# A change to a kernel

A Trainium2 kernel in raw Bass. Each change is traced through the code before it is run; then its result is given, and at the end why.

## The inputs

From the reference program:

~~~python
D_MODEL = 1024
BATCH = 1
SEQ = 256
DEPTH = 2
HEAD_DIM = 64
CONV_CH = 512
CONV_K = 3
FOX_HEADS = 8
FOX_WIDTH = FOX_HEADS * HEAD_DIM
EVEN_IN = 3 * CONV_CH + 3 * FOX_WIDTH + FOX_HEADS
Q_BLOCK = 128
NSA_GROUPS = 4
NSA_HPG = 4
NSA_HEADS = NSA_GROUPS * NSA_HPG
NSA_WIDTH = NSA_HEADS * HEAD_DIM
NSA_KV = NSA_GROUPS * HEAD_DIM
CMP_LEN = 32
CMP_STRIDE = 16
SLC_LEN = 64
SLC_TOPN = 16
WINDOW = 512
SLC_QCHUNK = 16
ODD_IN = NSA_WIDTH + 6 * NSA_KV + 3 * NSA_HEADS
REL_BUCKETS = 32
REL_MAX_DIST = 128
PEER_HEADS = 8
PEER_NKEYS = 128
PEER_EXPERTS = PEER_NKEYS * PEER_NKEYS
PEER_QDIM = 128
PEER_TOPK = 16
PEER_CHUNK = 128
N_EVEN = (DEPTH + 1) // 2
N_ODD = DEPTH // 2
EPS = 1e-6
NEG_INF = -1e30
FORCE_SCORE = 1e6
N_HEADS = D_MODEL // HEAD_DIM
SWA_Q_HEADS = N_HEADS // 2
SWA_KV_HEADS = max(1, SWA_Q_HEADS // 4)
MOBA_HEADS = N_HEADS - SWA_Q_HEADS
SWA_WIDTH = SWA_Q_HEADS * HEAD_DIM
SWA_KV_WIDTH = SWA_KV_HEADS * HEAD_DIM
MOBA_WIDTH = MOBA_HEADS * HEAD_DIM
def setup_inputs(seed=0):
    out = dict(first_inputs(seed))
    for name, value in second_inputs(seed + 1).items():
        if name != "x":
            out[name + "_2"] = value
    return out
def setup_inputs(seed=0):
    import zlib
    import numpy as np
    out = dict(_drawn_inputs(seed))
    spreads = {}
    factors = {'ada_b': 3.166,
     'even_q_g': 8.0,
     'even_k_g': 8.0,
     'odd_b_gate': 48.79,
     'odd_q_g': 8.0,
     'odd_k_g': 8.0,
     'odd_cmp_pos': 4.393,
     'ada_b_2': 2.764,
     'mix_b_in_2': 5.7,
     'attn_sinks_2': 4.736,
     'group_gain_2': 8.207,
     'rel_table': 4.234}
    for name, (base, spread) in spreads.items():
        noise = np.random.default_rng([zlib.crc32(name.encode()), seed]).standard_normal(out[name].shape)
        drawn = base * np.exp(spread * noise) if base else spread * noise
        out[name] = jnp.asarray(drawn.astype(out[name].dtype))
    for name, factor in factors.items():
        out[name] = (out[name] * factor).astype(out[name].dtype)
    return out
~~~

## The kernel

This version passes the check below. Parts that the changes do not touch are left out, as marked.

~~~python
import math
from contextlib import ExitStack
import numpy as np
import concourse.bass as bass
from concourse import mybir
F32 = mybir.dt.float32
U32 = mybir.dt.uint32
ALU = mybir.AluOpType
ACT = mybir.ActivationFunctionType
AX = mybir.AxisListType
P = 128
S = 256
TT = S // P
D = 1024
KD = D // P
HD = 64
SCALE = HD ** -0.5
EPS = 1e-6
BIG = 1e30
FMAX = 3.0e38
UNIT = 1024
SLOTS = 4
FF = 2816
NF = FF // P
NE = 128
PH = 8
TOPK = 16
NCMP = 15
CMP_LEN = 32
NVEC = 30
TW = 384
_COLS = [("ident", P), ("ones", P), ("bd", P), ("iota", P), ("cmask", TW), ("rowmask", 1),
         ("adab", NVEC * KD), ("c", 2 * KD), ("norm", 4 * KD), ("pre", 6 * KD), ("post", 6 * KD),
         ("convw", 12), ("bf", 1), ("fqg", 1), ("fkg", 1), ("nqg", 1), ("nkg", 3),
         ("pos", 2 * CMP_LEN), ("w2", 2 * P), ("keys", 2 * NE), ("bgate", 48),
         ("mixb", 2 * 13), ("gain", 2 * KD), ("sinks", 2 * 8)]
COL = {}
# ... lines 38 to 41 left out
NPAR = _at
TAB = {"rel": (0, 16), "rel2": (16, 16), "hot": (32, 512), "mask": (544, 512), "mask2": (1056, 512)}
NTAB = 1568
MIX0_UNITS = 1 + 24 + 8
MIX1_UNITS = 12 + 8 + 1 + 8 + 8
PEER_UNITS = 8 + 2 * NE
FFN_UNITS = 3 * NF
HYB_UNITS = 2 + 16 + 8
PHASES = ["mix0", "peer0", "mix1", "peer1", "ffn0", "hyb0", "ffn1", "ffn2", "hyb1", "ffn3"]
_SIZE = {"mix0": MIX0_UNITS, "mix1": MIX1_UNITS, "peer": PEER_UNITS, "ffn": FFN_UNITS, "hyb": HYB_UNITS}
def phase_units(name):
    return _SIZE[name] if name in _SIZE else _SIZE[name[:-1]]
def program(nc, xT, par, tab, vrow, ada, stream, outT, upto=None):
    phases = PHASES[:upto]
    start = {}
    units = 0
    for ph in phases:
        start[ph] = units
        units += phase_units(ph)
    att0 = {"mix0": 0, "mix1": 8, "hyb0": 8 + 48, "hyb1": 8 + 48 + 16}
    pair0 = {"mix0": 0, "mix1": 4, "hyb0": 12, "hyb1": 20}
    bias0 = {"mix1": 0, "hyb0": 4, "hyb1": 8}
    hn0 = {"mix0": 0, "mix1": 8}
    norm_no = {"mix0": 0, "peer0": 1, "mix1": 2, "peer1": 3}
    k = 4
    for ph in PHASES[4:]:
        norm_no[ph] = k
        k += 2
    with ExitStack() as ctx:
        def sb(name, shape, dt=F32):
            return ctx.enter_context(nc.sbuf_tensor(name, shape, dt))
        def sem(name):
            return ctx.enter_context(nc.semaphore(name))
        bias_rows = nc.dram_tensor("bias_rows", (32, P * 512), F32).ap()
        ps = [ctx.enter_context(nc.psum_tensor(f"ps{i}", [P, 512], F32)) for i in range(8)]
# ... lines 77 to 83 left out
        small = sb("small", [P, 64])
        arena = sb("arena", [P, NE, S])
        score = sb("score", [P, TT, 16, NE])
# ... lines 87 to 90 left out
        def cut(n, shape=None):
            a = used[0]
            used[0] += n
            assert used[0] <= NE * S
            return flat[:, a:a + n]
        def pc(name, i=0, n=None):
            a, w = COL[name]
            return prm[:, a + i:a + i + (w - i if n is None else n)]
        ident, ones, bd, iota = pc("ident"), pc("ones"), pc("bd"), pc("iota")
# ... lines 100 to 149 left out
        r_ab = sb("r_ab", [P, 2, NE], U32)
        r_abf = pick[:, 5:7, :]
        r_out = sb("r_out", [P, TT, 3, NE])
        r_outT = sb("r_outT", [P, 3, S])
        r_sum = small[:, 8:16]
        r_rec = small[:, 16:24]
        hot = score[:].rearrange("p a g n -> p (a g n)")[:, 0:2 * 2 * 4 * NE].rearrange(
            "p (b w t n) -> p b w t n", b=2, w=2, t=4)
        pq = eq[:].rearrange("p a b -> p (a b)")[:, 0:2 * S].rearrange("p (a b) -> p a b", a=2)
        passed = sem("passed")
        params_in = sem("params_in")
        loaded = [sem(f"unit_loaded{s}") for s in range(SLOTS)]
        unit_done = sem("unit_done")
        setup_done = sem("setup_done")
# ... lines 164 to 183 left out
        hn_std = sem("hn_std")
# ... lines 185 to 189 left out
        conv_c = sem("conv_c")
        conv_u = sem("conv_u")
# ... lines 192 to 201 left out
        o_done = sem("o_done")
        o_read = sem("o_read")
# ... lines 204 to 217 left out
        gelu_ready = sem("gelu_ready")
        rexp_in = sem("rexp_in")
        rexp_out = sem("rexp_out")
        route_ready = sem("route_ready")
        routeT_ready = sem("routeT_ready")
        routeT_read = sem("routeT_read")
        hot_ready = sem("hot_ready")
        g_ready = sem("g_ready")
        g_read = sem("g_read")
        out_done = sem("out_done")
        def slot_of(unit):
            return ring[:, unit % SLOTS, :].rearrange("p (k n) -> p k n", k=KD)
        def wait_unit(pe, unit, it=0, per=0):
            pe.wait_ge(loaded[unit % SLOTS], it * (per // SLOTS * 16) + 16 * (unit // SLOTS + 1))
        def wait_used(eng, unit, it=0, per=0):
            eng.wait_ge(unit_done, it * per + unit + 1)
        def wait_alone(eng, semaphore, value):
            eng.wait_ge(semaphore, value)
            eng.sem_inc(passed, 1)
        block = ctx.enter_context(nc.Block())
# ... lines 238 to 256 left out
        def _(pe):
            def products(out, unit, rhs, it=0, per=0, m=P, h_from=None):
                w = slot_of(unit)
                wait_unit(pe, unit, it, per)
                for kt in range(KD):
                    if h_from is not None:
                        pe.wait_ge(h_ready, h_from + kt + 1)
                    mm = pe.matmul(out, w[:, kt, 0:m], rhs(kt), start=(kt == 0), stop=(kt == KD - 1))
                mm.then_inc(unit_done, 1)
            def products_t(bank, unit, n=P, it=0, per=0, brow=None):
                w = slot_of(unit)
                wait_unit(pe, unit, it, per)
                for tt in range(TT):
                    out = bank[:, tt * n:(tt + 1) * n]
                    for kt in range(KD):
                        mm = pe.matmul(out, hT[:, kt, tt * P:(tt + 1) * P], w[:, kt, 0:n],
                                       start=(kt == 0), stop=(kt == KD - 1 and brow is None))
                    if brow is not None:
                        mm = pe.matmul(out, ones[0:1, :], brow, start=False, stop=True)
                mm.then_inc(unit_done, 1)
            def sum_squares(no):
                for kt in range(KD):
                    pe.wait_ge(sq_ready, 4 * no + kt // 2 + 1)
                    mm = pe.matmul(ps[0][:, 0:S], ones, sq[:, kt, :], start=(kt == 0), stop=(kt == KD - 1))
                mm.then_inc(ss_ready, 1)
            def head_norm(c, bank=ps[3]):
                pe.wait_ge(hn_sq, c + 1)
                pe.wait_ge(hn_std, c)
                pe.matmul(bank[:, 0:S], bd, hsq, start=True, stop=True).then_inc(hn_ss, 1)
            def scores(g, k, inst):
                pe.wait_ge(neg_ready, g + k + 1)
                h = slice(inst["half"] * HD, inst["half"] * HD + HD)
                bank = ps[4 + k % 2]
                if inst["kind"] == "cmp":
                    for tt in range(TT):
                        mm = pe.matmul(bank[:, tt * NCMP:(tt + 1) * NCMP], inst["q"][h, tt * P:(tt + 1) * P],
                                       inst["k"][h, :], start=True, stop=True)
                else:
                    row = inst.get("row")
                    for tt in range(TT):
                        out = bank[:, 0:P] if tt == 0 else bank[:, P:TW]
                        n = P * (tt + 1)
                        mm = pe.matmul(out, inst["q"][h, tt * P:(tt + 1) * P], inst["k"][h, 0:n],
                                       start=True, stop=row is None)
                        if row is not None:
                            mm = pe.matmul(out, ones[0:1, :], row(n), start=False, stop=True)
                mm.then_inc(s_ready, 1)
            def attend(g, k, inst, ahead=None, before=()):
                bank = ps[6 + k % 2]
                pr, pT = prob[:, k % 2], pt[:, k % 2]
                pe.wait_ge(pn_ready, g + k + 1)
                if inst["kind"] == "cmp":
                    for tt in range(TT):
                        mm = pe.transpose(bank[0:NCMP, tt * P:(tt + 1) * P], pr[:, tt * NCMP:(tt + 1) * NCMP], ident)
                else:
                    for b in range(3):
                        mm = pe.transpose(bank[:, b * P:(b + 1) * P], pr[:, b * P:(b + 1) * P], ident)
                mm.then_inc(t_ready, 1)
                if ahead is not None:
                    scores(g, k + 2, ahead)
                pe.wait_ge(pt_ready, g + k + 1)
                for semaphore, value in before:
                    pe.wait_ge(semaphore, value)
                half = inst["half"]
                out = ps[inst.get("bank", 2) + half][half * HD:half * HD + HD, 0:S]
                begins, ends = inst["begins"], inst["ends"]
                if inst["kind"] == "cmp":
                    mm = pe.matmul(out, inst["v"], pT[0:NCMP, 0:S], start=begins, stop=ends)
                else:
                    pe.matmul(out, inst["v"][0], pT[:, 0:S], start=begins, stop=False)
                    mm = pe.matmul(out[:, P:S], inst["v"][1], pT[:, S:TW], start=False, stop=ends)
                if inst["last"]:
                    mm.then_inc(o_done, 1)
            def output(unit):
                for n in range(KD):
                    products(ps[4 + n // 2][:, (n % 2) * S:(n % 2 + 1) * S], unit + n, lambda kt: oT[:, kt, :])
            def column_sums(bank, sums):
                for n in range(KD):
                    mm = pe.matmul(bank[:, n:n + 1], sums[:, n * P:(n + 1) * P], ones[:, 0:1], start=True, stop=True)
                mm.then_inc(ada_sum, 1)
            def spread(unit, it, per, rhs, first, last):
                w = slot_of(unit)
                wait_unit(pe, unit, it, per)
                for n in range(KD):
                    mm = pe.matmul(ps[4 + n // 2][:, (n % 2) * S:(n % 2 + 1) * S], w[:, n, :], rhs,
                                   start=first and n % 2 == 0, stop=last, skip_group_check=True)
                mm.then_inc(unit_done, 1)
            def mix0(u):
                products(ps[0][0:8, 0:S], u, lambda kt: hT[:, kt, :], m=8, h_from=0)
                u += 1
                pe.wait_ge(logf_ready, 1)
                h = lambda kt: hT[:, kt, :]
                with pe.Fori(0, 2) as i:
                    for e in range(2):
                        v = u + 6 * e
                        r = i * 2 + e
                        pe.wait_ge(conv_c, r)
                        products(ps[0][:, 0:S], v, h, i, 12)
                        pe.wait_ge(conv_u, r)
                        products(ps[1][:, 0:S], v + 1, h, i, 12)
                        pe.wait_ge(o_read, r)
                        head_norm(r * 2)
                        products_t(ps[2], v + 2, P, i, 12)
                        head_norm(r * 2 + 1)
                        pe.wait_ge(hn_out, r * 2 + 2)
                        if e == 0:
                            pe.wait_ge(cum_row, 16)
# ... lines 364 to 369 left out
                        products(ps[1][:, 0:S], v + 4, h, i, 12)
                        pe.wait_ge(v_ready, r + 1)
                        products(ps[2][:, 0:S], v + 5, h, i, 12)
                        attend(r * 2, 0, insts[0], before=((conv_out, r + 1),))
                        attend(r * 2, 1, insts[1])
                u += 24
                pe.wait_ge(o_read, 4)
                output(u)
                pe.wait_ge(ada_acc, 6)
                for a in range(4):
                    column_sums(ps[a], acc4[:, a])
            def mix1(u):
                h = lambda kt: hT[:, kt, :]
# ... lines 383 to 457 left out
            def hyb(ph, l, u):
# ... lines 459 to 492 left out
                u += 15
                pe.wait_ge(o_read, pair0[ph] + 8)
                pe.wait_ge(on_ready, 6 * l + 2)
                for grp in range(2):
# ... lines 497 to 520 left out
            def peer(ph, l, u):
# ... lines 522 to 539 left out
                with pe.Fori(0, NE // 4) as i:
                    for e in range(4):
                        pe.wait_ge(gelu_ready, i * 4 + (NE * l + e + 1))
                        products(ps[e % 2][:, 0:S], u + e, h, i, 4)
                u += NE
                for tt in range(TT):
                    pe.wait_ge(route_ready, TT * l + tt + 1)
                    for w in range(3):
                        mm = pe.transpose(ps[2][:, w * P:(w + 1) * P] if tt == 0 else ps[3][:, w * P:(w + 1) * P],
                                          r_out[:, tt, w, :], ident)
                    mm.then_inc(routeT_ready, 1)
                pe.wait_ge(routeT_read, TT * (l + 1))
                with pe.Fori(0, S // 8) as i:
                    for e in range(2):
                        pe.wait_ge(hot_ready, i * 2 + (S // 4 * l + e + 1))
                        pe.wait_ge(g_read, i * 2 + (S // 4 * l + e + 1))
                        for t in range(4):
                            mm = pe.matmul(ps[2 + e][:, t * NE:(t + 1) * NE], hot[:, e, 0, t, :], hot[:, e, 1, t, :],
                                           start=True, stop=True)
                        mm.then_inc(g_ready, 1)
                pe.wait_ge(g_read, S // 4 * (l + 1) + 2)
                for j in range(4):
                    spread(u + j, 0, 0, arena[:, j, :], j == 0, False)
                done = 4
                if l == 0:
                    with pe.Fori(0, 12) as i:
                        for b in range(2):
# ... lines 567 to 604 left out
        def _(act):
            def norm_in(no, ph):
                i = phases.index(ph)
                for q in range(4):
                    if i:
                        act.wait_ge(x_ready, KD * (i - 1) + 2 * q + 2)
                    nc.scalar.activation(sq[:, 2 * q:2 * q + 2, :], x[:, 2 * q:2 * q + 2, :], ACT.Square).then_inc(sq_ready, 1)
                act.wait_ge(ss_ready, no + 1)
                nc.scalar.activation(stat[:, 0], ps[0][:, 0:S], ACT.Sqrt, bias=eps, scale=1.0 / D).then_inc(std_ready, 1)
            def shift(ph, vec):
                n = norm_no_h[ph]
                for kt in range(KD):
                    act.wait_ge(mid_ready, KD * n + kt + 1)
                    nc.scalar.activation(hT[:, kt, :], hT[:, kt, :], ACT.Identity,
                                         bias=mods[:, vec, kt:kt + 1]).then_inc(h_ready, 1)
            def norm_out(no, unit_last):
                wait_used(act, unit_last)
                for q in range(4):
                    nc.scalar.activation(sq[:, 2 * q:2 * q + 2, :], ps[4 + q][:].rearrange("p (a b) -> p a b", a=2),
                                         ACT.Square).then_inc(sq_ready, 1)
                act.wait_ge(ss_ready, no + 1)
                nc.scalar.activation(stat[:, 0], ps[0][:, 0:S], ACT.Sqrt, bias=eps, scale=1.0 / D).then_inc(std_ready, 1)
            def head_norm(c, bank, n=S, b=0, sums=ps[3]):
                nc.scalar.activation(hsq[:, 0:n], bank[:, 0:n], ACT.Square).then_inc(hn_sq, 1)
                act.wait_ge(hn_ss, c + 1)
                nc.scalar.activation(hstd[:, b, 0:n], sums[:, 0:n], ACT.Sqrt, bias=eps, scale=1.0 / HD).then_inc(hn_std, 1)
            def exps(g, k, inst):
                act.wait_ge(neg_ready, g + k + 3)
                b = k % 2
                n = NCMP if inst["kind"] == "cmp" else None
                for tt in range(TT):
                    cols = slice(tt * NCMP, (tt + 1) * NCMP) if n else (slice(0, P) if tt == 0 else slice(P, TW))
                    a = nc.scalar.activation(prob[:, b, cols], neg[:, b, cols], ACT.Exp, bias=negm[:, b, tt:tt + 1],
                                             scale=-1.0, accum_out=rows[:, b, tt:tt + 1])
                    if inst.get("sink"):
                        a = nc.scalar.activation(sink_e[:, b, tt:tt + 1], nsk[:, inst["half"]:inst["half"] + 1],
                                                 ACT.Exp, bias=negm[:, b, tt:tt + 1], scale=-1.0)
                a.then_inc(exp_ready, 1)
            def turned(g, k, inst):
                act.wait_ge(t_ready, g + k + 1)
                if inst["kind"] == "cmp":
                    c = nc.scalar.copy(pt[0:NCMP, k % 2, 0:S], ps[6 + k % 2][0:NCMP, 0:S])
                else:
                    c = nc.scalar.copy(pt[:, k % 2, :], ps[6 + k % 2][:, 0:TW])
                c.then_inc(pt_ready, 1)
            def attention(g, insts):
                exps(g, 0, insts[0])
                exps(g, 1, insts[1])
                for k, inst in enumerate(insts):
                    turned(g, k, inst)
                    if k + 2 < len(insts):
                        exps(g, k + 2, insts[k + 2])
            def ada_load(n, it=0, per=0, count=4):
                for q in range(n, n + count):
                    if q >= SLOTS or per:
                        act.wait_ge(ada_used, it * per + (q - SLOTS + 1))
                    act.dma_start(adaw[:, q % SLOTS], ada[it * per + q] if per else ada[q]).then_inc(ada_loaded[q % SLOTS], 16)
# ... lines 662 to 719 left out
            def hyb(ph, l, u):
# ... lines 721 to 723 left out
                window = [dict(half=f, kind="full", sink=True) for f in range(2)]
                def pairs(i):
                    g = i * 4 + att0[ph]
                    exps(g, 0, window[0])
                    exps(g, 1, window[1])
                    wait_used(act, u + 2, i, 4)
                    nc.scalar.copy(v_sb[:, 0:2, :], ps[1][:, 0:S].rearrange("p (a b) -> p a b", a=2)).then_inc(v_ready, 1)
                    turned(g, 0, window[0])
                    turned(g, 1, window[1])
                    attention(g + 2, full)
                with act.Fori(0, 3) as i:
                    pairs(i)
                pairs(3)
                act.wait_ge(o_read, pair0[ph] + 8)
                for grp in range(2):
                    nc.scalar.activation(sq[:, 4 * grp:4 * grp + 4, :], oT[:, 4 * grp:4 * grp + 4, :], ACT.Square).then_inc(on_ready, 1)
                act.wait_ge(on_ready, 6 * l + 3)
                for grp in range(2):
                    a = nc.scalar.activation(conv_t[:, grp, :], ps[grp][:, 0:S], ACT.Sqrt, bias=eps, scale=1.0 / 512)
                a.then_inc(on_ready, 1)
            def ffn(no, u):
                with act.Fori(0, NF // 2) as i:
                    for e in range(2):
                        wait_used(act, u + 2 * e, i, 4)
                        nc.scalar.activation(sl[:, e, :], ps[2 * e][:, 0:S], ACT.Silu).then_inc(silu_ready, 1)
            def peer(l, u):
# ... lines 750 to 759 left out
                for tt, (lo, hi) in enumerate(((0, third), (third, 2 * third), (2 * third, NE // 4))):
                    with act.Fori(lo, hi) as i:
                        for e in range(4):
                            wait_used(act, u + e, i, 4)
                            nc.scalar.activation(arena[:, i * 4 + e, :], ps[e % 2][:, 0:S],
                                                 ACT.Gelu_apprx_tanh).then_inc(gelu_ready, 1)
                    if tt < TT:
                        act.wait_ge(rexp_in, TT * l + tt + 1)
                        nc.scalar.activation(r_out[:, tt, 2, :], r_cv[:].rearrange("p g k -> p (g k)"),
                                             ACT.Exp).then_inc(rexp_out, 1)
                if l == 0:
                    act.wait_ge(g_read, S // 4 + 2)
                    ada_load(48)
                    with act.Fori(0, 24 * KD // SLOTS - 1) as i:
                        ada_load(52, i, SLOTS)
            act.wait_ge(params_in, 48)
            act.wait_ge(setup_done, 1)
            nc.scalar.activation(cact, pc("c"), ACT.Silu).then_inc(c_ready, 1)
# ... lines 778 to 799 left out
        def _(dve):
            V = nc.vector
            def norm_in(ph, vec, gain):
                V.scalar_tensor_tensor(out=acol[:], in0=mods[:, vec + 1, :], scalar=1.0, in1=gain, op0=ALU.add, op1=ALU.mult)
                dve.wait_ge(std_ready, norm_no[ph] + 1)
                V.reciprocal(stat[:, 1], stat[:, 0])
                dve.drain()
                for kt in range(KD):
                    V.scalar_tensor_tensor(out=hT[:, kt, :], in0=x[:, kt, :], scalar=acol[:, kt:kt + 1], in1=stat[:, 1],
                                           op0=ALU.mult, op1=ALU.mult).then_inc(mid_ready, 1)
            def y_of(n):
                return ps[4 + n // 2][:, (n % 2) * S:(n % 2 + 1) * S]
            def add_plain(ph, vec):
                wait_used(dve, start[ph] + phase_units(ph) - 1)
                for n in range(KD):
                    V.scalar_tensor_tensor(out=x[:, n, :], in0=y_of(n), scalar=mods[:, vec + 2, n:n + 1], in1=x[:, n, :],
                                           op0=ALU.mult, op1=ALU.add).then_inc(x_ready, 1)
                dve.drain()
            def add_normed(ph, vec, post, factor):
                V.scalar_tensor_tensor(out=acol[:], in0=mods[:, vec + 2, :], scalar=factor, in1=post, op0=ALU.mult, op1=ALU.mult)
                dve.wait_ge(std_ready, norm_no[ph] + 2)
                V.reciprocal(stat[:, 1], stat[:, 0])
                dve.drain()
                for n in range(KD):
                    V.scalar_tensor_tensor(out=gtmp[:, n, :], in0=y_of(n), scalar=acol[:, n:n + 1], in1=stat[:, 1],
                                           op0=ALU.mult, op1=ALU.mult)
                dve.drain()
                for n in range(KD):
                    V.tensor_tensor(out=x[:, n, :], in0=x[:, n, :], in1=gtmp[:, n, :], op=ALU.add).then_inc(x_ready, 1)
                dve.drain()
            def head_norm(c, out, bank, gcol, n=S, b=0):
                dve.drain()
                dve.wait_ge(hn_std, c + 1)
                V.reciprocal(hrec[:, 0:n], hstd[:, b, 0:n])
                dve.drain()
                V.scalar_tensor_tensor(out=out, in0=bank[:, 0:n], scalar=gcol, in1=hrec[:, 0:n],
                                       op0=ALU.mult, op1=ALU.mult).then_inc(hn_out, 1)
            def lowest(g, k, inst):
                wait_alone(dve, s_ready, g + k + 1)
# ... lines 839 to 855 left out
            def normalize(g, k, inst):
                b = k % 2
                dve.wait_ge(exp_ready, g + k + 1)
                if "sink" in inst:
                    V.tensor_tensor(out=rows[:, b, :], in0=rows[:, b, :], in1=sink_e[:, b, :], op=ALU.add)
                    dve.drain()
                V.reciprocal(rinv[:, b, :], rows[:, b, :])
                dve.drain()
                for tt in range(TT):
                    if inst["kind"] == "cmp":
                        cols = slice(tt * NCMP, (tt + 1) * NCMP)
                    else:
                        cols = slice(0, P) if tt == 0 else slice(P, TW)
                    gate = inst["gate"][:, tt:tt + 1] if "gate" in inst else None
                    m = V.tensor_scalar(prob[:, b, cols], prob[:, b, cols], rinv[:, b, tt:tt + 1], gate, ALU.mult,
                                        ALU.bypass if gate is None else ALU.mult)
                m.then_inc(pn_ready, 1)
            def take_outputs(pairs, chunk, bank=2):
                dve.wait_ge(o_done, pairs + 1)
                V.tensor_copy(oT[0:HD, chunk, :], ps[bank][0:HD, 0:S])
                V.tensor_copy(oT[HD:P, chunk, :], ps[bank + 1][HD:P, 0:S]).then_inc(o_read, 1)
            def ada_part(sums, n, cc, first, it=0, per=0):
                for q in range(4):
                    k = (0 if first else 4) + q
                    dve.drain()
                    dve.wait_ge(ada_loaded[q], it * (per // SLOTS * 16) + 16 * (n // SLOTS + 1))
                    col = cact[:, cc + k:cc + k + 1]
                    if k == 0:
                        m = V.tensor_scalar(sums, adaw[:, q], col, None, ALU.mult)
                    else:
                        m = V.scalar_tensor_tensor(out=sums, in0=adaw[:, q], scalar=col, in1=sums, op0=ALU.mult, op1=ALU.add)
                    m.then_inc(ada_used, 1)
                if not first:
                    dve.drain()
                    V.tensor_copy(small[:, 60:61], sums[:, 0:1]).then_inc(ada_acc, 1)
            def ada_take(v, bank):
                V.tensor_tensor(out=mods[:, v, :], in0=bank[:, 0:KD],
                                in1=pc("adab").rearrange("p (v k) -> p v k", v=NVEC)[:, v, :], op=ALU.add).then_inc(ada_read, 1)
            def mix0(u):
# ... lines 895 to 898 left out
                V.scalar_tensor_tensor(out=ftmp[0:8, 1, :], in0=ftmp[0:8, 0, :], scalar=-1.0, in1=ftmp[0:8, 0, :],
                                       op0=ALU.mult, op1=ALU.min).then_inc(logf_ready, 1)
                dve.wait_ge(logf_act, 1)
                V.scalar_tensor_tensor(out=ftmp[0:8, 1, :], in0=ftmp[0:8, 0, :], scalar=0.0, in1=ftmp[0:8, 3, :],
                                       op0=ALU.min, op1=ALU.subtract)
                V.memset(ftmp[0:8, 2, :], 1.0)
                dve.drain()
                V.tensor_tensor_scan(cum[0:8, :], ftmp[0:8, 2, :], ftmp[0:8, 1, :], 0.0, ALU.mult, ALU.add).then_inc(cum_ready, 1)
                gq = small[:, 1:2]
                V.tensor_scalar(gq, pc("fqg"), -SCALE, None, ALU.mult)
# ... lines 909 to 911 left out
                with dve.Fori(0, 2) as i:
                    for e in range(2):
# ... lines 914 to 917 left out
                        insts = [dict(half=f, kind="full", row=True) for f in range(2)]
                        for k in range(2):
                            lowest(r * 2, k, insts[k])
                        for k in range(2):
                            normalize(r * 2, k, insts[k])
                        ada_part(acc4[:, r, :], 20 + 8 * e, 0, False, i, 16)
                        dve.wait_ge(conv_c, r + 1)
                        wait_used(dve, u + 6 * e + 4, i, 12)
                        V.tensor_tensor(out=u_pad[:, 2:S + 2], in0=ps[1][:, 0:S], in1=ccs, op=ALU.mult).then_inc(conv_u, 1)
                        dve.drain()
                        wc = [prm[:, w0:w0 + 12].rearrange("p (c k) -> p c k", k=3)[:, r, q:q + 1] for q in range(3)]
                        V.tensor_scalar(conv_t[:, 0, :], u_pad[:, 0:S], wc[0], None, ALU.mult)
                        dve.drain()
                        V.scalar_tensor_tensor(out=conv_t[:, 1, :], in0=u_pad[:, 1:S + 1], scalar=wc[1], in1=conv_t[:, 0, :],
                                               op0=ALU.mult, op1=ALU.add)
                        dve.drain()
                        V.scalar_tensor_tensor(out=conv_t[:, 0, :], in0=u_pad[:, 2:S + 2], scalar=wc[2], in1=conv_t[:, 1, :],
                                               op0=ALU.mult, op1=ALU.add)
                        dve.drain()
                        wait_used(dve, u + 6 * e + 5, i, 12)
                        V.tensor_tensor(out=oT[:, r, :], in0=ps[2][:, 0:S], in1=conv_t[:, 0, :], op=ALU.mult).then_inc(conv_out, 1)
                        take_outputs(r, r + 4)
                for a in range(4):
                    dve.wait_ge(ada_sum, 3 + a)
                    ada_take(2 + a, ps[a])
                dve.drain()
            def mix1(u):
                hn = hn0["mix1"]
# ... lines 946 to 953 left out
                V.tensor_tensor(out=gsum, in0=ps[2][:, 0:TT * 48].rearrange("p (a b) -> p a b", a=TT),
                                in1=pc("bgate").unsqueeze(1).to_broadcast([P, TT, 48]), op=ALU.add).then_inc(gate_z, 1)
                dve.wait_ge(gate_s, 1)
                g3 = gates[:].rearrange("p t (h y) -> p t h y", y=3)
                V.tensor_scalar(g3[:, 0, :, 0], g3[:, 0, :, 0], pc("rowmask"), None, ALU.mult).then_inc(gate_ready, 1)
                dve.drain()
                g6 = gates[:].rearrange("p t (a f j y) -> p t a f j y", a=2, f=2, j=4)
# ... lines 961 to 981 left out
            def hyb(ph, l, u):
                bcol = prm[:, COL["mixb"][0] + 13 * l:COL["mixb"][0] + 13 * l + 13]
                def project(out, bank, col, scale):
                    V.tensor_scalar(out, bank[:, 0:S], col, scale, ALU.add, ALU.mult).then_inc(q_ready, 1)
                sk = prm[:, COL["sinks"][0] + 8 * l:COL["sinks"][0] + 8 * l + 8].rearrange("p (j f) -> p j f", f=2)
                b3 = bcol[:, 0:4].rearrange("p (a b) -> p a b", b=1)
# ... lines 988 to 995 left out
                causal = [dict(half=f, kind="full", nb=1) for f in range(2)]
                def pairs(i, more):
                    g, r = i * 4 + att0[ph], i * 2 + pair0[ph]
                    V.tensor_scalar(nsk, sk[:, i, :], -1.0, None, ALU.mult)
# ... lines 1000 to 1034 left out
            def ffn(no, u):
                with dve.Fori(0, NF // 2) as i:
                    for e in range(2):
                        dve.wait_ge(silu_ready, i * 2 + (NF * no + e + 1))
                        wait_used(dve, u + 2 * e + 1, i, 4)
                        V.tensor_tensor(out=hid[:, i * 2 + e, :], in0=ps[2 * e + 1][:, 0:S], in1=sl[:, e, :],
                                        op=ALU.mult).then_inc(ffn_h, 1)
            def peer(l, u):
                dve.wait_ge(ps_read, PH * (l + 1))
                for tt in range(TT):
# ... lines 1045 to 1093 left out
                    for w in range(2):
# ... lines 1095 to 1102 left out
                        dve.drain()
                    dve.wait_ge(rexp_out, TT * l + tt + 1)
                    e3 = r_out[:, tt, 2, :].rearrange("p (h k) -> p h k", h=PH)
                    V.tensor_reduce(r_sum, e3, AX.X, ALU.add)
                    dve.drain()
                    V.reciprocal(r_rec, r_sum)
                    dve.drain()
                    V.tensor_tensor(out=e3, in0=e3, in1=r_rec.unsqueeze(2).to_broadcast([P, PH, TOPK]),
                                    op=ALU.mult).then_inc(route_ready, 1)
                for tt in range(TT):
                    dve.wait_ge(routeT_ready, TT * l + tt + 1)
                    V.tensor_copy(r_outT[:, :, tt * P:(tt + 1) * P],
                                  ps[2 + tt][:, 0:3 * P].rearrange("p (w t) -> p w t", w=3)).then_inc(routeT_read, 1)
                dve.drain()
                dve.wait_ge(gelu_ready, NE * (l + 1) + 2)
                def weigh(i, e):
                    dve.wait_ge(g_ready, i * 2 + (S // 4 * l + e + 1))
                    a = arena[:].rearrange("p j (c b t) -> p j c b t", b=2, t=4)[:, :, i, e, :]
                    V.tensor_tensor(out=a, in0=ps[2 + e][:].rearrange("p (t j) -> p j t", t=4), in1=a,
                                    op=ALU.mult).then_inc(g_read, 1)
                oT4 = r_outT[:].rearrange("p w (c b t) -> p w c b t", b=2, t=4)
                with dve.Fori(0, S // 8) as i:
                    for e in range(2):
                        for t in range(4):
                            V.tensor_scalar(hot[:, e, 0, t, :], iota, oT4[:, 0, i, e, t:t + 1], oT4[:, 2, i, e, t:t + 1],
                                            ALU.is_equal, ALU.mult)
                            m = V.tensor_scalar(hot[:, e, 1, t, :], iota, oT4[:, 1, i, e, t:t + 1], None, ALU.is_equal)
                        m.then_inc(hot_ready, 1)
                    for e in range(2):
                        weigh(i, e)
                if l == 0:
                    dve.drain()
                    for lo, hi, cc in ((0, 3, 0), (3, 12, KD)):
                        with dve.Fori(lo, hi) as i:
                            for b in range(2):
# ... lines 1138 to 1140 left out
                                dve.wait_ge(ada_sum, i * 2 + (6 + b + 1))
                                ada_take(i * 2 + (6 + b), ps[b])
            V.memset(eps, EPS)
            V.memset(small[:, 4:5], 0.0).then_inc(neg_ready, 2)
            V.memset(small[:, 5:6], 0.0).then_inc(ffn_h, 2)
            V.memset(small[:, 6:7], 0.0).then_inc(gelu_ready, 2)
            V.memset(small[:, 7:8], 0.0).then_inc(g_read, 2)
            V.memset(small[:, 24:25], 0.0).then_inc(setup_done, 1)
            dve.wait_ge(params_in, 48)
            h0 = TAB["hot"][0]
            V.tensor_scalar(tabs[0:32, h0:h0 + 512], tabs[0:32, h0:h0 + 512], -1.0, None, ALU.mult).then_inc(tab_ready, 1)
            dve.wait_ge(tab_read, 1)
            for a, name in enumerate(("mask", "mask2")):
# ... lines 1154 to 1187 left out
        def _(pool):
            G = nc.gpsimd
            def bias(e, f, head):
                src = bias_rows[head, 127:127 + P * 511].rearrange("(p w) -> p w", w=511)[:, 0:TW]
                pool.dma_start(nb[:, e, f, :], src).then_inc(bias_in[e], 16)
            def mix0():
                pool.wait_ge(cum_ready, 1)
                pool.dma_start(cumrow[0:1, :, :], cum[0:8, :]).then_inc(cum_row, 16)
            def mix1():
# ... lines 1197 to 1205 left out
                with pool.Fori(0, 4) as i:
                    for half in range(2):
                        pool.wait_ge(o_read, i * 2 + (half + pair0["mix1"] - 1))
                        for f in range(2):
                            bias(half, f, i + (8 * half + 4 * f))
                        G.tensor_copy(qs[:, half, :], qs_all[:, i * 2 + half, :]).then_inc(q_staged, 1)
            def hyb(ph, l):
                pool.wait_ge(x_ready, KD * phases.index(ph))
                if l == 0:
                    pool.dma_start(vr[0:1, :, :, :], vrow).then_inc(cum_row, 16)
                with pool.Fori(0, 4) as i:
                    for e in range(2):
                        pool.wait_ge(o_read, i * 2 + (e + pair0[ph] - 1))
                        for f in range(2):
                            bias(e, f, i + (16 + 4 * f) if e == 0 else i * 2 + (24 + f))
# ... lines 1221 to 1233 left out
def vec_of(ph):
    return 3 * PHASES.index(ph)
norm_no_h = {ph: i for i, ph in enumerate(PHASES)}
def column_units(w):
    n = w.shape[1] // P
    return np.ascontiguousarray(w.reshape(KD, P, n, P).transpose(2, 1, 0, 3)).reshape(n, P, UNIT)
def padded(w):
    out = np.zeros((w.shape[0], P), w.dtype)
    out[:, :w.shape[1]] = w
    return out
def columns(v):
    return np.ascontiguousarray(v.reshape(-1, P).T)
def twice(v):
    return np.concatenate([v, v]).reshape(P, 1)
def block_diagonal(w):
    out = np.zeros(w.shape[:-2] + (P, P), w.dtype)
    out[..., :HD, :HD] = w
    out[..., HD:, HD:] = w
    return out
def head_columns(w, heads):
    return np.concatenate([w[:, h * HD:(h + 1) * HD] for h in heads], axis=1)
def head_rows(w, heads):
    return np.concatenate([w[h * HD:(h + 1) * HD] for h in heads], axis=0)
NSA_ORDER = [(2 * half + f) * 4 + j for j in range(4) for half in range(2) for f in range(2)]
SWA_ORDER = [4 * f + j for j in range(4) for f in range(2)]
# ... lines 1259 to 1264 left out
    def experts(l):
        u = a["peer_u"][l].reshape(NE, NE, KD, P).transpose(1, 3, 2, 0).reshape(NE, P, UNIT)
        v = a["peer_v"][l].reshape(NE, NE, D).transpose(1, 0, 2)
        return [column_units(a["peer_w_q"][l]), u, v]
# ... lines 1269 to 1276 left out
    def ffn(l, n):
        g, u = column_units(a["ffn_w_gate_2"][l, n]), column_units(a["ffn_w_up_2"][l, n])
        return [np.stack([g, u], axis=1).reshape(2 * NF, P, UNIT), a["ffn_w_down_2"][l, n].reshape(NF, P, D)]
# ... lines 1280 to 1289 left out
def buckets(dist):
    n = np.maximum(dist, 0)
    nf = np.maximum(n, 1).astype(np.float32)
    large = 16 + (np.log(nf / np.float32(16)) / np.float32(math.log(128 / 16)) * np.float32(16)).astype(np.int32)
    return np.where(n < 16, n, np.minimum(large, 31))
def bias_constants():
    dist = 255 - np.arange(512)
    hot = ((buckets(dist)[None] == np.arange(32)[:, None]) & (dist >= 0)[None]).astype(np.float32)
    causal = np.where(dist >= 0, 0.0, BIG).astype(np.float32)
    window = np.where((dist >= 0) & (dist < 128), 0.0, BIG).astype(np.float32)
    mask = np.broadcast_to(causal, (16, 512))
    mask2 = np.concatenate([np.broadcast_to(window, (8, 512)), np.broadcast_to(causal, (8, 512))])
    return hot, mask, mask2
# ... lines 1303 to 1336 left out
def packed_tables(a):
    hot, mask, mask2 = bias_constants()
    out = np.zeros((32, NTAB), np.float32)
    for name, v in (("rel", a["rel_table"]), ("rel2", a["rel_bias_2"]), ("hot", hot), ("mask", mask), ("mask2", mask2)):
        c, w = TAB[name]
        out[:v.shape[0], c:c + w] = v
    return out
def packed_ada(a):
    def cut(w):
        l, _, n = w.shape
        return w.reshape(l, KD, P, n // UNIT, UNIT).transpose(0, 3, 1, 2, 4).reshape(-1, P, UNIT)
    return np.concatenate([cut(a["ada_w"]), cut(a["ada_w_2"])], axis=0)
def layout(a):
    b = a["mix_b_in_2"]
    vrow = np.stack([np.concatenate([b[l, 640:768], b[l, 1792:2304]]) for l in range(2)]).reshape(1, 2, 5, P)
    return {
        "xT": np.ascontiguousarray(a["x"][0].T.reshape(KD, P, S).transpose(1, 0, 2)),
        "par": packed_params(a), "tab": packed_tables(a), "vrow": np.ascontiguousarray(vrow),
        "ada": packed_ada(a), "stream": weight_stream(a),
    }
def build(nc, arrays, upto=None):
    args = [nc.dram_tensor(n, v.shape, F32, kind="ExternalInput").ap() for n, v in arrays.items()]
    out = nc.dram_tensor("outT", (P, KD, S), F32, kind="ExternalOutput").ap()
    program(nc, *args, out, upto=upto)
def kernel(**inputs):
    import concourse.bacc as bacc
    from concourse.bass_utils import run_bass_kernel_spmd
    arrays = layout({k: np.asarray(v) for k, v in inputs.items()})
    nc = bacc.Bacc("TRN2", target_bir_lowering=False, num_devices=1)
    build(nc, arrays)
    got = run_bass_kernel_spmd(nc, [arrays], core_ids=[0]).results[0]["outT"]
    return np.ascontiguousarray(got.transpose(1, 0, 2).reshape(D, S).T).reshape(1, S, D)
~~~

## The check

Each version is built for the chip and then run in the instruction-level simulator with its race detector on. The run must end, and the outputs must be finite and agree with the reference within bounds. A version can fail by a data race, a semaphore race, a deadlock, NaN or inf, wrong values, a read of memory that it has not written, or a refusal by the build. The simulator fills memory that was never written with NaN and refuses most reads of bytes that still belong to an earlier tile.

## Change 1, to the kernel above

~~~diff
--- before.py
+++ after.py
@@ -27,6 +27,7 @@
 TOPK = 16
 NCMP = 15
 CMP_LEN = 32
+GB = 4
 NVEC = 30
 TW = 384
 _COLS = [("ident", P), ("ones", P), ("bd", P), ("iota", P), ("cmask", TW), ("rowmask", 1),
@@ -59,7 +60,7 @@
         start[ph] = units
         units += phase_units(ph)
     att0 = {"mix0": 0, "mix1": 8, "hyb0": 8 + 48, "hyb1": 8 + 48 + 16}
-    pair0 = {"mix0": 0, "mix1": 4, "hyb0": 12, "hyb1": 20}
+    pair0 = {"mix0": 1, "mix1": 5, "hyb0": 13, "hyb1": 21}
     bias0 = {"mix1": 0, "hyb0": 4, "hyb1": 8}
     hn0 = {"mix0": 0, "mix1": 8}
     norm_no = {"mix0": 0, "peer0": 1, "mix1": 2, "peer1": 3}
@@ -153,8 +154,8 @@
         r_outT = sb("r_outT", [P, 3, S])
         r_sum = small[:, 8:16]
         r_rec = small[:, 16:24]
-        hot = score[:].rearrange("p a g n -> p (a g n)")[:, 0:2 * 2 * 4 * NE].rearrange(
-            "p (b w t n) -> p b w t n", b=2, w=2, t=4)
+        hot = score[:].rearrange("p a g n -> p (a g n)").rearrange(
+            "p (b w t n) -> p b w t n", b=GB, w=2, t=4)
         pq = eq[:].rearrange("p a b -> p (a b)")[:, 0:2 * S].rearrange("p (a b) -> p a b", a=2)
         passed = sem("passed")
         params_in = sem("params_in")
@@ -222,6 +223,7 @@
         routeT_ready = sem("routeT_ready")
         routeT_read = sem("routeT_read")
         hot_ready = sem("hot_ready")
+        hot2_ready = sem("hot2_ready")
         g_ready = sem("g_ready")
         g_read = sem("g_read")
         out_done = sem("out_done")
@@ -281,7 +283,7 @@
                 mm.then_inc(ss_ready, 1)
             def head_norm(c, bank=ps[3]):
                 pe.wait_ge(hn_sq, c + 1)
-                pe.wait_ge(hn_std, c)
+                pe.wait_ge(hn_std, c + 1)
                 pe.matmul(bank[:, 0:S], bd, hsq, start=True, stop=True).then_inc(hn_ss, 1)
             def scores(g, k, inst):
                 pe.wait_ge(neg_ready, g + k + 1)
@@ -350,11 +352,11 @@
                     for e in range(2):
                         v = u + 6 * e
                         r = i * 2 + e
-                        pe.wait_ge(conv_c, r)
+                        pe.wait_ge(conv_c, r + 1)
                         products(ps[0][:, 0:S], v, h, i, 12)
-                        pe.wait_ge(conv_u, r)
+                        pe.wait_ge(conv_u, r + 1)
                         products(ps[1][:, 0:S], v + 1, h, i, 12)
-                        pe.wait_ge(o_read, r)
+                        pe.wait_ge(o_read, r + pair0["mix0"])
                         head_norm(r * 2)
                         products_t(ps[2], v + 2, P, i, 12)
                         head_norm(r * 2 + 1)
@@ -373,7 +375,7 @@
                         attend(r * 2, 0, insts[0], before=((conv_out, r + 1),))
                         attend(r * 2, 1, insts[1])
                 u += 24
-                pe.wait_ge(o_read, 4)
+                pe.wait_ge(o_read, pair0["mix0"] + 4)
                 output(u)
                 pe.wait_ge(ada_acc, 6)
                 for a in range(4):
@@ -549,15 +551,17 @@
                                           r_out[:, tt, w, :], ident)
                     mm.then_inc(routeT_ready, 1)
                 pe.wait_ge(routeT_read, TT * (l + 1))
-                with pe.Fori(0, S // 8) as i:
-                    for e in range(2):
-                        pe.wait_ge(hot_ready, i * 2 + (S // 4 * l + e + 1))
-                        pe.wait_ge(g_read, i * 2 + (S // 4 * l + e + 1))
+                pe.wait_ge(gelu_ready, NE * (l + 1) + 2)
+                with pe.Fori(0, S // 4 // GB) as i:
+                    for e in range(GB):
+                        pe.wait_ge(hot_ready, i * GB + (S // 4 * l + e + 1))
+                        pe.wait_ge(hot2_ready, i * GB + (S // 4 * l + e + 1))
+                        pe.wait_ge(g_read, i * GB + (S // 4 * l + e + 1))
                         for t in range(4):
-                            mm = pe.matmul(ps[2 + e][:, t * NE:(t + 1) * NE], hot[:, e, 0, t, :], hot[:, e, 1, t, :],
+                            mm = pe.matmul(ps[e][:, t * NE:(t + 1) * NE], hot[:, e, 0, t, :], hot[:, e, 1, t, :],
                                            start=True, stop=True)
                         mm.then_inc(g_ready, 1)
-                pe.wait_ge(g_read, S // 4 * (l + 1) + 2)
+                pe.wait_ge(g_read, S // 4 * (l + 1) + GB)
                 for j in range(4):
                     spread(u + j, 0, 0, arena[:, j, :], j == 0, False)
                 done = 4
@@ -767,8 +771,20 @@
                         act.wait_ge(rexp_in, TT * l + tt + 1)
                         nc.scalar.activation(r_out[:, tt, 2, :], r_cv[:].rearrange("p g k -> p (g k)"),
                                              ACT.Exp).then_inc(rexp_out, 1)
+                act.wait_ge(routeT_read, TT * (l + 1))
+                oT4 = r_outT[:].rearrange("p w (c b t) -> p w c b t", b=GB, t=4)
+                with act.Fori(0, S // 4 // GB) as i:
+                    for c in range(0, GB, 2):
+                        for e in range(c, c + 2):
+                            act.wait_ge(g_ready, i * GB + (S // 4 * l + e + 1))
+                            for t in range(4):
+                                nc.scalar.activation(hot[:, e, 1, t, :], iota, ACT.Square, bias=oT4[:, 1, i, e, t:t + 1])
+                        act.drain()
+                        for e in range(c, c + 2):
+                            nc.scalar.activation(hot[:, e, 1, :, :], hot[:, e, 1, :, :], ACT.Relu, bias=1.0,
+                                                 scale=-1.0).then_inc(hot2_ready, 1)
                 if l == 0:
-                    act.wait_ge(g_read, S // 4 + 2)
+                    act.wait_ge(g_read, S // 4 + GB)
                     ada_load(48)
                     with act.Fori(0, 24 * KD // SLOTS - 1) as i:
                         ada_load(52, i, SLOTS)
@@ -829,7 +845,7 @@
                 dve.drain()
             def head_norm(c, out, bank, gcol, n=S, b=0):
                 dve.drain()
-                dve.wait_ge(hn_std, c + 1)
+                dve.wait_ge(hn_std, c + 2)
                 V.reciprocal(hrec[:, 0:n], hstd[:, b, 0:n])
                 dve.drain()
                 V.scalar_tensor_tensor(out=out, in0=bank[:, 0:n], scalar=gcol, in1=hrec[:, 0:n],
@@ -921,7 +937,7 @@
                         for k in range(2):
                             normalize(r * 2, k, insts[k])
                         ada_part(acc4[:, r, :], 20 + 8 * e, 0, False, i, 16)
-                        dve.wait_ge(conv_c, r + 1)
+                        dve.wait_ge(conv_c, r + 2)
                         wait_used(dve, u + 6 * e + 4, i, 12)
                         V.tensor_tensor(out=u_pad[:, 2:S + 2], in0=ps[1][:, 0:S], in1=ccs, op=ALU.mult).then_inc(conv_u, 1)
                         dve.drain()
@@ -936,7 +952,7 @@
                         dve.drain()
                         wait_used(dve, u + 6 * e + 5, i, 12)
                         V.tensor_tensor(out=oT[:, r, :], in0=ps[2][:, 0:S], in1=conv_t[:, 0, :], op=ALU.mult).then_inc(conv_out, 1)
-                        take_outputs(r, r + 4)
+                        take_outputs(r + pair0["mix0"], r + 4)
                 for a in range(4):
                     dve.wait_ge(ada_sum, 3 + a)
                     ada_take(2 + a, ps[a])
@@ -1111,24 +1127,30 @@
                                     op=ALU.mult).then_inc(route_ready, 1)
                 for tt in range(TT):
                     dve.wait_ge(routeT_ready, TT * l + tt + 1)
-                    V.tensor_copy(r_outT[:, :, tt * P:(tt + 1) * P],
-                                  ps[2 + tt][:, 0:3 * P].rearrange("p (w t) -> p w t", w=3)).then_inc(routeT_read, 1)
+                    toks = slice(tt * P, (tt + 1) * P)
+                    V.tensor_copy(r_outT[:, 0:3:2, toks], ps[2 + tt][:, 0:3 * P].rearrange("p (w t) -> p w t", w=3)[:, 0:3:2, :])
+                    V.tensor_scalar(r_outT[:, 1, toks], ps[2 + tt][:, P:2 * P], -1.0, None, ALU.mult)
+                    dve.drain()
+                    V.tensor_copy(small[:, 61:62], r_outT[:, 1, tt * P:tt * P + 1]).then_inc(routeT_read, 1)
                 dve.drain()
                 dve.wait_ge(gelu_ready, NE * (l + 1) + 2)
                 def weigh(i, e):
-                    dve.wait_ge(g_ready, i * 2 + (S // 4 * l + e + 1))
-                    a = arena[:].rearrange("p j (c b t) -> p j c b t", b=2, t=4)[:, :, i, e, :]
-                    V.tensor_tensor(out=a, in0=ps[2 + e][:].rearrange("p (t j) -> p j t", t=4), in1=a,
+                    dve.wait_ge(g_ready, i * GB + (S // 4 * l + e + 1 + GB))
+                    a = arena[:].rearrange("p j (c b t) -> p j c b t", b=GB, t=4)[:, :, i, e, :]
+                    V.tensor_tensor(out=a, in0=ps[e][:].rearrange("p (t j) -> p j t", t=4), in1=a,
                                     op=ALU.mult).then_inc(g_read, 1)
-                oT4 = r_outT[:].rearrange("p w (c b t) -> p w c b t", b=2, t=4)
-                with dve.Fori(0, S // 8) as i:
-                    for e in range(2):
-                        for t in range(4):
-                            V.tensor_scalar(hot[:, e, 0, t, :], iota, oT4[:, 0, i, e, t:t + 1], oT4[:, 2, i, e, t:t + 1],
+                oT4 = r_outT[:].rearrange("p w (c b t) -> p w c b t", b=GB, t=4)
+                def first_rows(i, e):
+                    for t in range(4):
+                        m = V.tensor_scalar(hot[:, e, 0, t, :], iota, oT4[:, 0, i, e, t:t + 1], oT4[:, 2, i, e, t:t + 1],
                                             ALU.is_equal, ALU.mult)
-                            m = V.tensor_scalar(hot[:, e, 1, t, :], iota, oT4[:, 1, i, e, t:t + 1], None, ALU.is_equal)
-                        m.then_inc(hot_ready, 1)
-                    for e in range(2):
+                    m.then_inc(hot_ready, 1)
+                with dve.Fori(0, S // 4 // GB) as i:
+                    for e in range(GB):
+                        first_rows(i, e)
+                        if e >= GB // 2:
+                            weigh(i, e - GB // 2)
+                    for e in range(GB // 2, GB):
                         weigh(i, e)
                 if l == 0:
                     dve.drain()
@@ -1144,7 +1166,10 @@
             V.memset(small[:, 4:5], 0.0).then_inc(neg_ready, 2)
             V.memset(small[:, 5:6], 0.0).then_inc(ffn_h, 2)
             V.memset(small[:, 6:7], 0.0).then_inc(gelu_ready, 2)
-            V.memset(small[:, 7:8], 0.0).then_inc(g_read, 2)
+            V.memset(small[:, 7:8], 0.0).then_inc(g_read, GB)
+            for semaphore in (conv_c, conv_u, hn_std, o_read):
+                dve.sem_inc(semaphore, 1)
+            dve.sem_inc(g_ready, GB)
             V.memset(small[:, 24:25], 0.0).then_inc(setup_done, 1)
             dve.wait_ge(params_in, 48)
             h0 = TAB["hot"][0]
~~~

### Trace

1. The diff, hunk by hunk.
- `GB = 4` is added.
- `pair0` rises by one for all four attention phases: mix0 0→1, mix1 4→5, hyb0 12→13, hyb1 20→21.
- `hot` becomes a view of all of `score` with b=GB.
- A semaphore `hot2_ready` is added.
- PE `head_norm` waits `hn_std` for c+1 (was c).
- PE mix0 waits `conv_c` and `conv_u` for r+1, `o_read` for r+`pair0["mix0"]`, and later `o_read` for `pair0["mix0"] + 4`.
- The PE peer loop runs 16 trips of 4 over banks ps[0..3], with new waits on `gelu_ready` and `hot2_ready`.
- ACT peer builds `hot[:, e, 1]` with Square then Relu.
- DVE `head_norm` waits `hn_std` for c+2, and mix0 waits `conv_c` for r+2.
- DVE mix0 calls `take_outputs(r + pair0["mix0"], r + 4)`.
- DVE peer negates row 1 of `r_outT`, changes `weigh`, and splits out `first_rows`.
- DVE setup increments `g_read` by GB, conv_c/conv_u/hn_std/o_read by 1, and `g_ready` by GB.

2. `hot` size. `score` holds TT·16·NE = 2·16·128 = 4096 floats per partition. The new view needs GB·2·4·NE = 4·2·4·128 = 4096. It fits exactly, and no SBUF is added. `iota` is [P,128] and `hot[:, e, 1, t, :]` is [P,128], so the shapes agree.

3. `conv_c`. DVE sets 1. PE at r=0 waits 1, met by DVE alone, because ACT's increment needs the product that PE issues after this wait. ACT then brings it to 2, and DVE at r=0 waits r+2 = 2. At r=3 PE waits 4 (1+3) and DVE waits 5 (1+4). Can two different increments meet one wait? The DVE increment comes before the PE wait, which comes before ACT's, so the order is fixed. The lines of ACT's mix0 are left out; the count in the passing code was one per r.

4. `conv_u`. DVE sets 1 and adds one per r. PE waits 1, 2, 3, 4 for r=0..3, each equal to 1 plus the trips already done. Consistent.

5. `hn_std`. DVE sets 1, and ACT adds one per head_norm. PE at c=0 waits 1, DVE waits 2 after ACT's first. For c=7 PE waits 8 and DVE waits 9. The shift is uniform, and both helper functions are printed.

6. `o_read`. It is incremented only in `take_outputs`, plus the initial 1. PE at r=0 waits 1 (met at setup), at r=1 waits 2, and before `output` waits 5 = 1+4. Pool in mix1 waits `i * 2 + (half + pair0["mix1"] - 1)` = 4 at first, one below the 5 reached after mix0, the same slack as before. On `o_read` alone the shift is coherent.

7. `o_done`. In mix0 `pair0` now also feeds `take_outputs`, whose first line is unchanged: `dve.wait_ge(o_done, pairs + 1)`. Mix0 previously passed r and waited r+1; it now passes r+1 and waits r+2. Is `o_done` raised by one at setup to match? The setup tuple is `(conv_c, conv_u, hn_std, o_read)`, and the only other pre-increments are `g_read` and `g_ready`. `o_done` is not there. Its only printed increment is in `attend`: `if inst["last"]: mm.then_inc(o_done, 1)`.

8. How many `o_done` increments per pair? The lines that set `last` in mix0 are left out, so the count is taken from the passing waits. Those waited for 1, 2, 3, 4 in mix0. With an increment per half, the wait of 1 would be met after half 0 alone, while half 1's matmul into `ps[3][HD:P]` was still unordered with the copy. It would drift further: after mix0 the count would be 8 against waits of 4. The passing version runs clean under the race detector with waits rising one per pair, so there is one increment per pair.

9. Trace of r=0. DVE finishes the convolution, increments `conv_out` to 1, and enters `take_outputs(1, 4)`, waiting `o_done` ≥ 2. PE runs `attend` for k=0 (its `before` wait, `conv_out` ≥ 1, is met) and k=1. `o_done` becomes 1.

10. PE at e=1, r=1: `conv_c` ≥ 2 is met, the product goes to ps[0]; `conv_u` ≥ 2 is met, the product goes to ps[1]; then `pe.wait_ge(o_read, r + pair0["mix0"])` asks for 2. `o_read` is 1 and its next increment is the second copy in `take_outputs`, which DVE has not reached. DVE needs the second `o_done`, which PE issues only in attend of r=1, past this wait. Can another engine raise either? `o_done` is raised by PE's `attend`, `o_read` by DVE's `take_outputs`; ACT and Pool only wait on `o_read` in the printed lines. PE and DVE therefore wait on each other for ever, in every schedule.

11. Remaining places, briefly. `g_ready` starts at 4: ACT at i=0 waits 1..4, met at once; DVE `weigh(0,0)` waits 5, PE's first. At the last trip of l=0, i=15 and e=3, `weigh` waits 60+4+4 = 68 = 4+64. `g_read` starts at 4: PE's first-trip waits 1..4 pass, and its end wait is 64+4 = 68. ACT reuse of `hot[:, e, 1]` at trip i waits 4i+e+1, the PE group of trip i−1. DVE reuse of `hot[:, e, 0]` follows that trip's `weigh`. No cycle there: ACT's first half needs only g_ready of the previous trip.

12. The arithmetic: bias is minus the index, Square gives (iota − index)², Relu(1 − that) gives 1 at equality and 0 elsewhere for integers. ps[0] and ps[1] are taken over after `gelu_ready` reaches its final count, so ACT's reads of them are done. Row 1 is drained before the `routeT_read` increment that ACT waits on. Operands are SBUF or PSUM on ACT and DVE with fp32, which is legal.

13. Weighing. The peer rewrite shows no fault and lies after mix0, the first phase. Nothing printed points to a build refusal. The certain fault is the `o_done` wait that moved with `pair0` without a matching initial increment. The forecast is a hang in the first head pair of mix0, with DVE on `o_done` ≥ 2 and PE on `o_read` ≥ 2.

Verdict before the run: it deadlocks (chance of passing: 4 in 100).

### Result

The version deadlocked.

~~~text
DeadlockException: Deadlock detected!
simulate(): machine quiescent with 10 timeline(s) still parked — deadlock:
  Core 0: PE waits for DVE, DVE waits for PE.
  The program has branches, so an instruction said to be still to come may never run.
  Core 0: PE is stuck at I-8932 (FusedRegOps, just before kernel.py:287): o_read (Sem150) is 1 and must be >= 2. DVE I-5799 (TensorCopy, kernel.py:892) would add 1, but comes 3 instructions after I-9099, where DVE is stuck; 11 more instructions would add to it.
  Core 0: DVE is stuck at I-9099 (FusedRegOps, just before kernel.py:891): o_done (Sem149) is 1 and must be >= 2. PE I-304 (Matmult, kernel.py:329) adds 1 on each pass of its loop, and PE is stuck in that loop at I-8932; 11 more instructions would add to it.
  Core 0: ACT is stuck at I-3971 (Activation, kernel.py:634): hn_ss (Sem130) is 2 and must be >= 3. PE I-209 (Matmult, kernel.py:287) adds 1 on each pass of its loop, and PE is stuck in that loop at I-8932; 12 more instructions would add to it.
  Core 0: PL is stuck at I-8726 (TensorTensor, kernel.py:1227): kv_raw (Sem154) is 0 and must be >= 2. ACT I-4566 (TensorCopy, kernel.py:696) wo
~~~

## Trying a fix

Step 7 found it; steps 9 and 10 close the cycle. DVE at kernel.py:891 has o_done 1 and needs 2; PE at kernel.py:287 has o_read 1 and needs 2. The wait must drop its `+ 1`, since `pairs` now begins at one.

~~~diff
--- before.py
+++ after.py
@@ -888,5 +888,5 @@
                 m.then_inc(pn_ready, 1)
             def take_outputs(pairs, chunk, bank=2):
-                dve.wait_ge(o_done, pairs + 1)
+                dve.wait_ge(o_done, pairs)
                 V.tensor_copy(oT[0:HD, chunk, :], ps[bank][0:HD, 0:S])
                 V.tensor_copy(oT[HD:P, chunk, :], ps[bank + 1][HD:P, 0:S]).then_inc(o_read, 1)
~~~

In mix0 `take_outputs` now waits for 1, 2, 3, 4, matching the one `o_done` per pair, and each copy then releases PE through `o_read`. The later phases likely pass counts built on the raised `pair0`; a left-out caller with a literal count would wait one too low and race. The rewritten peer loop also runs for the first time. Its printed counts agree, so passing is likely, with the hidden lines as the main risk. Chance of passing: 83 in 100.

The patched version passed the check.

The run ended and passed, so the wait of `o_done` ≥ `pairs` suffices; the patched version was not run on a chip. The patch cures the fault, gives up no overlap, and keeps the whole change. An initial increment of `o_done` beside the other four at setup would be another place to mend. The forecast guessed that left-out callers build on `pair0`; the pass fits that, but does not show those lines.

## Why change 1 failed

The rule is that a wait's threshold may count only increments that can occur before it, and it comes from the code and the message. Before the change, `take_outputs(r, r + 4)` passed a base that started at zero, so `pairs + 1` asked for exactly the pairs PE had finished. The change passes a base one higher and leaves `o_done` without an initial increment, so the wait asks for a pair that PE attends only after its own wait on `o_read`. A chip would hang too; the Trainium skill's hang-debugging page lists unsatisfiable semaphore waits as a cause.

The trace in hindsight. The verdict before the run was right. Step 7 decided it by finding that `o_done` is missing from the setup tuple, and step 10 closed the cycle. One statement in step 7 is false: `g_read` and `g_ready` are not the only other pre-increments, because setup also raises `neg_ready`, `ffn_h` and `gelu_ready` by 2. None of them is `o_done`, so the finding stands. Step 8 rested on left-out mix0 lines for one `o_done` increment per pair; the message bears it out for the first pair. Step 3 took ACT's `conv_c` count from unseen lines, and the patched version passes with those waits. Steps 11 and 12 found no fault in the peer rewrite; the failing run stopped before it, and the patched version, which differs only in the `o_done` wait, ran it in the simulator.

To carry over. When a semaphore gets an initial increment and a shared base such as `pair0` is shifted to match, check every wait that uses the base: one on another semaphore that was not pre-incremented now asks for one too many.
